# A change to a kernel

A Trainium2 kernel in raw Bass. Each change is traced through the code before it is run; then its result is given, and at the end why.

## The inputs

From the reference program:

~~~python
D_MODEL = 2048
BATCH = 1
SEQ = 256
DEPTH = 1
DEC_BATCH = 8
DEC_SEQ = 4
PAST_LEN = 256
PAGE_SIZE = 128
D_MIX = D_MODEL
CONV_CH = D_MIX // 2
CONV_W = 31
N_HEADS = 8
HEAD_DIM = (D_MIX - CONV_CH) // N_HEADS
ATT_W = N_HEADS * HEAD_DIM
ROT_DIM = HEAD_DIM // 4
ROPE_THETA = 500000.0
WINDOWS = (128, 512, 2048)
DILATIONS = (1, 4, 16)
Q_BLOCK = 128
WIN_MAX = max(WINDOWS)
ATT_SCALE = HEAD_DIM ** -0.5
IN_COLS = 2 * CONV_CH + 3 * ATT_W
N_ADA = 6
PEER_HEADS = 8
PEER_NKEYS = 128
PEER_DK = 128
PEER_TOPK = 16
N_EXPERTS = PEER_NKEYS * PEER_NKEYS
TOK_BLOCK = 128
EPS = 1e-6
kernel_name = 'hymba_conformer_dilated_peer_decode_step'
_drawn_inputs = setup_inputs
def setup_inputs(seed: int = 0) -> dict:
    key = jax.random.key(seed)
    ks = jax.random.split(key, 24)
    def nrm(k, shape, scale):
        return jax.random.normal(k, shape, jnp.float32) * scale
    lw = min(WIN_MAX, PAST_LEN)
    return {
        'x_prompt': nrm(ks[0], (BATCH, SEQ, D_MODEL), 1.0),
        'x_sample': nrm(ks[1], (DEC_BATCH, DEC_SEQ, D_MODEL), 1.0),
        'cache_k': nrm(ks[2], (DEPTH, DEC_BATCH, lw, N_HEADS, HEAD_DIM), 1.0),
        'cache_v': nrm(ks[3], (DEPTH, DEC_BATCH, lw, N_HEADS, HEAD_DIM), 1.0),
        'state_conv': nrm(ks[4], (DEPTH, DEC_BATCH, CONV_W - 1, CONV_CH), 0.5),
        'c_prompt': nrm(ks[5], (BATCH, D_MODEL), 1.0),
        'c_sample': nrm(ks[6], (DEC_BATCH, D_MODEL), 1.0),
        'w_ada': nrm(ks[7], (DEPTH, D_MODEL, N_ADA * D_MODEL), 0.1 * D_MODEL ** -0.5),
        'b_ada': nrm(ks[8], (DEPTH, N_ADA * D_MODEL), 0.01),
        'norm1_g': 1.0 + nrm(ks[9], (DEPTH, D_MODEL), 0.02),
        'w_in': nrm(ks[10], (DEPTH, D_MODEL, IN_COLS), D_MODEL ** -0.5),
        'conv_w': nrm(ks[11], (DEPTH, CONV_W, CONV_CH), CONV_W ** -0.5),
        'conv_b': nrm(ks[12], (DEPTH, CONV_CH), 0.01),
        'conv_ln_g': 1.0 + nrm(ks[13], (DEPTH, CONV_CH), 0.02),
        'conv_ln_b': nrm(ks[14], (DEPTH, CONV_CH), 0.01),
        'attn_out_g': 1.0 + nrm(ks[15], (DEPTH, N_HEADS, HEAD_DIM), 0.02),
        'w_out': nrm(ks[16], (DEPTH, D_MIX, D_MODEL), D_MIX ** -0.5),
        'norm2_g': 1.0 + nrm(ks[17], (DEPTH, D_MODEL), 0.02),
        'peer_wq': nrm(ks[18], (DEPTH, D_MODEL, PEER_HEADS * 2 * PEER_DK), D_MODEL ** -0.5),
        'peer_keys': nrm(ks[19], (DEPTH, PEER_HEADS, 2, PEER_NKEYS, PEER_DK), PEER_DK ** -0.5),
        'peer_u': nrm(ks[20], (DEPTH, N_EXPERTS, D_MODEL), D_MODEL ** -0.5),
        'peer_v': nrm(ks[21], (DEPTH, N_EXPERTS, D_MODEL), PEER_HEADS ** -0.5),
        'final_g': 1.0 + nrm(ks[22], (D_MODEL,), 0.02),
    }
def setup_inputs(seed=0):
    import zlib
    import numpy as np
    out = dict(_drawn_inputs(seed))
    spreads = {}
    factors = {'conv_b': 3.907,
     'conv_ln_g': 25.892,
     'conv_ln_b': 52.957,
     'final_g': 22.194,
     'attn_out_g': 18.397,
     'norm2_g': 14.639}
    for name, (base, spread) in spreads.items():
        noise = np.random.default_rng([zlib.crc32(name.encode()), seed]).standard_normal(out[name].shape)
        drawn = base * np.exp(spread * noise) if base else spread * noise
        out[name] = jnp.asarray(drawn.astype(out[name].dtype))
    for name, factor in factors.items():
        out[name] = (out[name] * factor).astype(out[name].dtype)
    return out
~~~

## The kernel

This version passes the check below. Parts that the changes do not touch are left out, as marked.

~~~python
from contextlib import ExitStack
import concourse.bass as bass
from concourse import mybir
F32 = mybir.dt.float32
F32R = mybir.dt.float32r
BF16 = mybir.dt.bfloat16
U32 = mybir.dt.uint32
ALU = mybir.AluOpType
ACT = mybir.ActivationFunctionType
AX_X = mybir.AxisListType.X
P = 128
D = 2048
KC = D // P
SEQ = 256
DB, DS = 8, 4
TS = DB * DS
T = SEQ + TS
NC = 1 + DB
# ... lines 19 to 24 left out
GW_P = HIST + SEQ
GW_S = HIST + DS
GW = GW_P + DB * GW_S
H = 8
E = 128
ROT = 32
SCALE = float(E) ** -0.5
EPS = 1e-6
N_ADA = 6
# ... lines 34 to 40 stand in the diff
NG = NK // GI
PP = GI // 2
AHEAD = 2 * GI
AHEAD_TOPK = 12
# ... lines 45 to 62 left out
Q_OUT = Q_QKV + 12
Q_WQ = Q_OUT + KC // 2
Q_PEER = Q_WQ + KC // 2
CW = 32
# ... lines 67 to 80 stand in the diff
def tokens_at(n):
    return [t for t in range(NGT) if token_unit(t) == n]
def batches_at(n, delay):
    return [i for i in range(NGT // 8) if spread_unit(8 * i + 7) + delay == n]
# ... lines 85 to 92 left out
ZB = TS + DS
# ... lines 94 to 107 left out
def layer_kernel(nc, xT_d, cT_d, glu0_d, w_ada_d, w_in_d, w_out_d, w_q_d, keys_d, u_d, v_d, u_rows, v_rows, ck_d, cv_d,
                 vecs_d, consts_d, masks_d, y_d, k_out, v_out, conv_out):
    spill_d = nc.dram_tensor("x1_spill", [P, KC * T], F32).ap()
    gates_d = nc.dram_tensor("gates", [TBLKS, P, NK * TB], F32).ap()
    base = [16512]
    def at(name, shape, dt, offset):
        return nc.alloc_sbuf_tensor_at(name, shape, dt, offset=offset)
# ... lines 115 to 128 left out
    x_at = base[0]
    xT = sb("xT", [P, KC, T])
    mods_at = base[0]
    mods = sb("mods", [P, N_ADA * KC, NC])
# ... lines 133 to 139 left out
    m_g5 = sb("m_g5", [P, KC, NC])
    tmp_s = sb("tmp_s", [P, 2, TS])
    small = sb("small", [P, 64])
    peer = base[0]
    c_wide = sb("c_wide", [P, KC, CW])
    ada_row = [sb(f"ada_row{b}", [P, 512]) for b in range(2)]
    zone = base[0]
# ... lines 147 to 161 left out
    pT_s = at("pT_s", [TS, P], F32, zone + 90752)
    o_row = at("o_row", [P, P], F32, zone + 74752)
    prod = at("prod", [P, TS, CONV_W], F32, zone + 67072)
    sig = at("sig", [P, T], F32, zone + 71040)
    cT = at("cT", [P, KC, NC], F32, zone + 74752)
    masks = at("masks", [P, M_N], F32, zone + 76288)
    zq = at("zq", [P, 4, DB * ZB], F32, zone + 84480)
# ... lines 169 to 174 left out
    zp = at("zp", [P, 2 * 4, DB * ZB], F32, act_hi_at + 18432)
# ... lines 176 to 201 left out
    gl_ahead = at("gl_ahead", [P, AHEAD, ND], F32, x_at)
    ahead_in = [at(f"ahead_in{k}", [P, UNIT], F32,
                   16512 + 4 * UNIT * k if k < 12 else peer + (24960, 29056, 59904, 89472)[k - 12]) for k in range(16)]
    ada_late = [at(f"ada_late{k}", [P, UNIT], F32, zone + offset) for k, offset in enumerate(
        (16384, 20480, 0, 4096, 8192, 12288, 54784, 58880, 62976, 71168, 86784, 67072))]
    w_first = [at(f"w_first{b}", [P, 2, 2, ND], F32R, peer + 3328 * b) for b in range(2)]
    w_rest = [at(f"w_rest{b}", [P, 2, 2, ND], F32R, peer + 6656 + 3328 * b) for b in range(PP - 1)]
    zs = [at(f"zs{b}", [P, 2, ND], F32, peer + 16640 + 1664 * b) for b in range(2)]
    gl = [at(f"gl{b}", [P, 2, ND], F32, peer + 19968 + 1664 * b) for b in range(2)]
    w_f = at("w_f", [P, 2, ND], F32, peer + 23296)
    acc = at("acc", [P, KC, 2, ND], F32, peer + 24960)
# ... lines 213 to 220 stand in the diff
    y_kept = [at(f"y_kept{b}", [P, 4, P], F32, peer + 92544 + 2048 * b) for b in range(2)]
    x2 = at("x2", [P, KC, T], F32, peer + 51584)
    y_new = at("y_new", [P, KC, NGT], F32, peer + 76160)
    one1 = [at(f"one1_{b}", [P, 8, NK], F32, peer + 4096 * b) for b in range(2)]
# ... lines 225 to 231 stand in the diff
    small_at = mods_at + 4 * N_ADA * KC * NC + 4 * V_CW
    idx = at("idx", [P, NGT], U32, small_at)
    hid_s = at("hid_s", [P, NGT], F32, small_at + 384)
    w_s = at("w_s", [P, NGT], F32, small_at + 768)
    w_col = [at(f"w_col{b}", [P, TS], F32, rs_at + 256 + 128 * b) for b in range(2)]
    e_f = at("e_f", [P, NGT], F32, rs_at + 512)
    fin = at("fin", [P, KC, T], F32, x_at)
    assert zone + 91264 <= nc.sbuf_usable_end
    ident, ones = consts[:, K_ID:K_ID + P], consts[:, K_ONE:K_ONE + P]
    iota = consts[:, K_IOTA:K_IOTA + NK]
    with ExitStack() as ctx:
        def sem(name):
            return ctx.enter_context(nc.semaphore(name))
        zb = ctx.enter_context(nc.psum_tensor("zb", [P, 4, 512], F32))
        vb = ctx.enter_context(nc.psum_tensor("vb", [P, 4, 512], F32))
# ... lines 247 to 330 left out
        qp_copied = sem("qp_copied")
# ... lines 332 to 344 left out
        g2_out = [sem(f"g2_out{b}") for b in range(2)]
# ... lines 346 to 353 left out
        hs_turned = sem("hs_turned")
        hs_copied = sem("hs_copied")
        hs_split = sem("hs_split")
# ... lines 357 to 366 left out
        token_used = sem("token_used")
        ys_copied = sem("ys_copied")
        ys_turned = sem("ys_turned")
        x1_in = sem("x1_in")
# ... lines 371 to 375 left out
        dve_step = sem("dve_step")
# ... lines 377 to 400 left out
        def split_hi(act, q, s):
# ... lines 402 to 407 left out
            act.activation(hi[s][:, :], raw[4 * (q % 2) + s], ACT.Copy).then_inc(hi_ready, 1)
# ... lines 409 to 448 left out
        def project(pe, q, parity, tile, after=None):
            for s in range(4):
                bank = 2 * parity + s // 2
# ... lines 452 to 557 left out
        def _(pool):
# ... lines 559 to 561 left out
            pool.tensor_tensor(sq[:, :, :], xT[:, :, :], xT[:, :, :], ALU.mult).then_inc(sq_ready, 1)
            pool.wait_ge(vecs_in, 16)
            pool.wait_ge(mods_ready, ADA_FIRST + 2)
            with pool.Fori(0, CT) as ct:
                pool.wait_ge(glu_ready, ct + 2)
                row = glu[:, bass.ds(ct, 1), GW_P:GW]
                window = bass.AP(row.tensor, row.offset, [list(row.ap[0]), [GW_S, DB], [1, DS], [1, CONV_W]])
                taps = vecs[:, bass.ds(V_CW + CONV_W * ct, CONV_W)]
                taps = bass.AP(taps.tensor, taps.offset, [list(taps.ap[0]), [0, DB], [0, DS], [1, CONV_W]])
                out = prod[:, :, :].rearrange("p (b s) w -> p b s w", b=DB)
                pool.tensor_tensor(out, window, taps, ALU.mult).then_inc(prod_step, 1)
                for k, n in enumerate((16, 8, 4, 2)):
# ... lines 574 to 578 left out
                pool.tensor_tensor(conv_y[:, bass.ds(ct, 1), SEQ:T].rearrange("p c t -> p t c"), prod[:, :, 0:1],
# ... lines 580 to 582 left out
            pool.dma_start(conv_out, glu[:, :, SEQ:GW]).then_inc(hist_out, 16)
            def spread_q(g):
                pool.tensor_copy(zq[:, :, :].rearrange("p h (b x) -> p h b x", x=ZB)[:, :, :, 0:DS],
                                 qkvT[:, 4 * g:4 * g + 4, SEQ:T].rearrange("p h (b s) -> p h b s", b=DB)) \
# ... lines 587 to 611 left out
            spread_q(1)
            for n in range(20, 32):
                load_cache(n)
            pool.wait_ge(h_split, 2)
# ... lines 616 to 622 stand in the diff
                pool.tensor_copy(twice[i][:, :, :, :], tokens.unsqueeze(2).to_broadcast([P, KC, 2, NT])) \
                    .then_inc(twice_ready, 1)
            def gather(dst, rows_d, t, done):
                pool.indirect_dma_start(out=dst[:, :], out_offset=None, in_=rows_d,
                                        in_offset=bass.IndirectOffsetOnAxis(ap=idx[:, t:t + 1], axis=0)) \
                    .then_inc(done, 16)
            def load_gates(g):
                src = gates_d[:, :, GI * TB * g:GI * TB * (g + 1)].rearrange("b p x -> p b x")
# ... lines 631 to 638 stand in the diff
                for t in range(8 - ON_POOL, 8):
                    c = 8 * g + t
                    last = pool.tensor_scalar(one1[g % 2][:, t, :], iota, i1T[:, c:c + 1], gT[:, c:c + 1],
                                              ALU.is_equal, ALU.mult)
# ... lines 643 to 645 left out
            keep_block(TBLKS - 1)
            for b in range(2):
                pool.wait_ge(g2_out[b], 16 * ((TBLKS + 1 - b) // 2))
# ... lines 649 to 659 left out
            for g in range(1, NG - 1):
# ... lines 661 to 663 left out
                for n in range(32 * (g - 2), 32 * (g - 1)):
# ... lines 665 to 668 left out
                    for t in spreads_at(n):
                        if t + 2 < NGT:
                            pool.wait_ge(dots_done, t + 1)
                            gather(ug[t % 2], u_rows, t + 2, ug_in[t % 2])
                    for t in tokens_at(n):
                        if t + 2 < NGT:
                            pool.wait_ge(token_used, t + 1)
                            gather(vg[t % 2], v_rows, t + 2, vg_in[t % 2])
            pool.wait_ge(token_used, NGT)
# ... lines 678 to 682 left out
        def _(act):
# ... lines 684 to 708 left out
            act.activation(c_wide[:, :, 0:NC], cT[:, :, :], ACT.Silu).then_inc(silu_done, 1)
            def ada_out(n, b):
                act.wait_ge(row_turned, n + 1)
                act.wait_ge(ada_used, 8 * n + 8)
                act.activation(ada_row[b][:, :], vb[:, 1 + b, :], ACT.Copy).then_inc(row_copied, 1)
            def first_tile(n, b):
                ada_out(n, b)
            def normed_hi(c, done, scale, shift):
# ... lines 717 to 722 left out
                act.activation(act_hi[:, 4 * c:4 * c + 4, :], hF[:, 4 * c:4 * c + 4, :], ACT.Copy).then_inc(h_hi, 1)
# ... lines 724 to 768 left out
            def probs_out(p):
# ... lines 770 to 772 left out
                act.activation(pT[p % 2][:, :], vb[:, 2, 0:384], ACT.Copy).then_inc(pT_ready, 1)
            def sample_probs_out(g):
# ... lines 775 to 781 left out
                act.activation(pT_s[:, :], zb[0:TS, 3, 256:384], ACT.Copy).then_inc(zp_ready, 1)
            def head_out(p):
                act.wait_ge(o_ready, p + 1)
                act.activation(oT[:, p, 0:SEQ], vb[:, 3, 0:256], ACT.Copy).then_inc(o_copied, 1)
            def sample_rows(g):
                act.wait_ge(o_rows, g + 1)
                act.activation(o_row[:, :], zb[:, 3, 384:512], ACT.Copy).then_inc(o_rows_copied, 1)
            def sample_heads_out(g):
                act.wait_ge(so_ready, g + 1)
                act.activation(oT[:, 4 * g:4 * g + 4, SEQ:T], zb[:, 3, 384:512].rearrange("p (h t) -> p h t", h=4),
                               ACT.Copy).then_inc(so_copied, 1)
# ... lines 793 to 799 left out
            def v_rows(g):
# ... lines 801 to 803 left out
                bank = vb[:, 3, :] if g in (0, 5) else zb[:, g - 1, :]
                act.activation(v_tok[0:n, tile, 512 * half:512 * half + 512], bank[0:n, :], ACT.Copy) \
                    .then_inc(v_copied, 1)
            for j in range(12):
# ... lines 808 to 814 left out
                act.activation(qkvT[:, 2 * j:2 * j + 2, :], pair, ACT.Copy).then_inc(qkv_evac, 1)
# ... lines 816 to 852 left out
            act.activation(act_hi[:, 0:CT, :], conv_y[:, :, :], ACT.Copy).then_inc(h_hi, 1)
# ... lines 854 to 865 left out
            act.activation(sq_at[:, :, SEQ:T], oT[:, :, SEQ:T], ACT.Square).then_inc(o_sq, 1)
            act.activation(head_rows[:, :, :], ident[0:H, 0:H].unsqueeze(2).to_broadcast([H, H, P]), ACT.Copy)
# ... lines 868 to 870 left out
            for half in range(2):
                split_hi(act, Q_OUT + 1, half)
                act.wait_ge(o_normed, half + 1)
                act.activation(act_hi[:, CT + 4 * half:CT + 4 * half + 4, :], oT[:, 4 * half:4 * half + 4, :], ACT.Copy) \
# ... lines 875 to 878 left out
            def last_mods(k):
                n, b = ADA_BEFORE + ADA_MIXER + k, k % 2
                act.wait_ge(row_turned, n + 3)
                for c in range(4):
                    last = act.activation(m_g5[:, 4 * k + c, :], vb[:, 3, 64 * b + NC * c:64 * b + NC * c + NC],
# ... lines 884 to 909 left out
            def score_copy(j):
# ... lines 911 to 913 left out
                act.activation(s_q[j % 2][:, :, :], vb[:, j % 2, :].rearrange("p (k d) -> p k d", k=4), ACT.Copy) \
                    .then_inc(s_copied, 1)
            for j in range(KC // 2):
                b = j % 2
                if j == 2:
                    act.wait_ge(spilled, 16)
# ... lines 920 to 928 stand in the diff
                    act.wait_ge(unit_used, 4 * Q_PEER + 4)
# ... lines 930 to 935 stand in the diff
                    score_copy(1)
            score_copy(KC // 2 - 1)
            act.activation(s_s[:, :, :], vb[:, 3, :].rearrange("p (k d) -> p k d", k=4), ACT.Copy).then_inc(s_copied, 1)
            def gate_exp(tt):
# ... lines 940 to 942 left out
            def picks_out(tt):
                t0, n = TOK_TILES[tt]
                act.wait_ge(picks_turned, tt + 1)
                for c, dst in enumerate((i1T, i2T, gT)):
                    act.activation(dst[:, t0:t0 + n], zb[:, 2, c * P:c * P + n], ACT.Copy) \
                        .then_inc(picks_copied, 1)
            def ahead_out(i):
                act.wait_ge(ahead_used, 2 * i + 2)
                act.activation(gl_ahead[:, i, :], zb[:, i % 2, 0:ND], ACT.Gelu).then_inc(ahead_gelu, 1)
# ... lines 952 to 966 left out
            ahead_out(AHEAD_TOPK - 1)
            def round_w(e, pp, par):
                out = w_first[par] if pp == 0 else w_rest[pp - 1]
                act.wait_ge(w_mid, e + 1)
# ... lines 971 to 977 stand in the diff
                    rows = vb[:, 2 * k:2 * k + 2, :].rearrange("p a (t i) -> p (a t) i", t=4)
                    out = stage[b][:, :, 8 * k:8 * k + 8].rearrange("p i t -> p t i")
                    kept = G_first[:, :, blk, :].rearrange("p b (i t) -> p b i t", t=TB)[:, :, :, 8 * k:8 * k + 8]
                    firsts = act.activation(kept, rows[:, :, 0:2 * GI].rearrange("p t (b i) -> p b i t", b=2), ACT.Copy)
                    if g == G_GROUPS - 1:
                        firsts.then_inc(first_kept, 1)
                        round_w(0, 0, 0)
                    act.activation(out, rows, ACT.Copy).then_inc(g_copied, 1)
                    if g in ahead_ends:
                        ahead_out(AHEAD_TOPK + ahead_ends.index(g))
# ... lines 988 to 994 stand in the diff
                b = p % 2
                act.wait_ge(z_sum, 2 * p + 2)
                act.activation(gl[b][:, :, :], zs[b][:, :, :], ACT.Gelu).then_inc(gelu_done, 1)
            def weigh_hi(g, pp, par):
# ... lines 999 to 1002 left out
                act.activation(out[:, :, 0, :], w_f[:, :, :], ACT.Copy).then_inc(w_hi_done, 1)
            def keep_sums():
                act.activation(ys[:, :], vb[:, 2, :], ACT.Copy).then_inc(ys_copied, 1)
            def beside(n):
# ... lines 1007 to 1009 left out
                for i, t in enumerate(BATCH_ENDS):
                    if n == token_unit(t) + 1:
                        act.wait_ge(token_used, t + 1)
                        keep_sums()
                    if i < 2 and n == token_unit(t) + 3:
                        act.wait_ge(ys_turned, i + 1)
                        act.activation(y_kept[i][:, :, :].rearrange("p k t -> p (k t)"), vb[:, 2, :], ACT.Copy) \
# ... lines 1017 to 1079 left out
        def _(pe):
# ... lines 1081 to 1089 left out
            def ada_quad(slots, n, b, part):
# ... lines 1091 to 1093 left out
                for s in range(4):
# ... lines 1095 to 1097 left out
                    for j in range(2):
                        k = 2 * u + j
                        rows = out[CW * (k % 4):CW * (k % 4) + CW, :]
# ... lines 1101 to 1165 left out
            def turn_values(g):
# ... lines 1167 to 1170 left out
                bank = vb[:, 3, :] if g in (0, 5) else zb[:, g - 1, :]
# ... lines 1172 to 1202 left out
            def sample_turn(g):
# ... lines 1204 to 1209 left out
                pe.transpose(zb[0:TS, 3, 256:384], ex_s[:, 256:288], ident).then_inc(s_turned, 1)
# ... lines 1211 to 1239 left out
            def turn_sample_rows(g):
                pe.wait_ge(o_rows_copied, g + 1)
                pe.transpose(zb[:, 3, 384:512], o_row[:, :], ident).then_inc(so_ready, 1)
# ... lines 1243 to 1347 left out
            def key_scores(j):
                pe.wait_ge(qp_copied, j + 1)
                if j >= 2:
                    pe.wait_ge(s_copied, j - 1)
                for hp in range(2 * j, 2 * j + 2):
# ... lines 1353 to 1356 left out
                    last = pe.matmul(vb[TS * (hp // 4):TS * (hp // 4) + TS, 3, NK * (hp % 4):NK * (hp % 4) + NK],
                                     qpT[:, hp, SEQ:T], keysT[:, hp, :], start=True, stop=True)
# ... lines 1359 to 1363 left out
                if quarter == 0:
                    late_half(15)
            turn_row(ADA_TILES - 1, 1)
            pe.wait_ge(h_split, 3)
# ... lines 1368 to 1390 stand in the diff
            key_scores(KC // 2 - 1)
            def turn_picks(tt):
                n, groups = TOK_TILES[tt][1], H // TOPK_HEADS[tt]
                m = P // groups
# ... lines 1395 to 1397 left out
                for c in range(3):
                    for g in range(groups):
                        rows = slice(n * g, n * g + n)
                        last = pe.matmul(zb[m * g:m * g + m, 2, c * P:c * P + n], picks[rows, c, 0:m],
                                         ident[rows, rows], start=True, stop=True)
                last.then_inc(picks_turned, 1)
            def ahead(c):
# ... lines 1405 to 1412 left out
                done = pe.matmul(zb[:, i % 2, 0:ND], ahead_in[ahead_slot(u)][:, P * (c % 8):P * (c % 8) + P],
                                 hF[:, k, 0:ND], start=(k == 0), stop=(k == KC - 1))
# ... lines 1415 to 1450 left out
            def u_quad(q, p, pp, n=None, ahead_banks=False):
                for s in range(4):
# ... lines 1453 to 1459 left out
                    for j in range(8):
                        k = 8 * (s % 2) + j
                        w_h, w_l = hi[s][:, j * P:(j + 1) * P], lo[4 * (q % 2) + s][:, j * P:(j + 1) * P]
                        if k == KC - 1:
                            pe.matmul(out[:, 0:ND], w_l, act_hl[:, k, 0, 0:ND], start=False, stop=False)
                        last = pe.matmul(out[:, 0:2 * ND], w_h, act_hl[:, k, :, 0:ND], start=(k == 0), stop=(k == KC - 1))
                        if k < KC - 1:
                            last = pe.matmul(out[:, 0:ND], w_l, act_hl[:, k, 0, 0:ND], start=False, stop=False)
# ... lines 1468 to 1470 left out
            def v_blocks(q, c, par, out, e0, e1):
                s = c % 4
                for e in range(e0, e1):
                    v_h, v_l = hi[s][:, P * e:P * e + P], lo[4 * (q % 2) + s][:, P * e:P * e + P]
                    w = w_first[par] if e < 2 else w_rest[e // 2 - 1]
                    if e == GI - 1:
                        pe.matmul(out[:, 0:ND], v_l, w[:, e % 2, 0, :], start=False, stop=False)
                    last = pe.matmul(out[:, 0:2 * ND], v_h, w[:, e % 2, :, :], start=(e == 0), stop=(e == GI - 1))
                    if e < GI - 1:
                        last = pe.matmul(out[:, 0:ND], v_l, w[:, e % 2, 0, :], start=False, stop=False)
                return last
            def v_unit(q, g, c, par):
                if g < 2:
                    pe.wait_ge(vb_free, KC * g + c + 1)
                else:
                    wait_bank(v_slot(g, c))
                pe.wait_ge(lo_ready, 4 * q + c % 4 + 5)
# ... lines 1488 to 1499 stand in the diff
                                     start=True, stop=True)
                last.then_inc(spread, 1)
            def value_token(t):
                b = t % 2
                if t and t % TS == 0:
                    pe.wait_ge(ys_kept, t // TS)
                pe.wait_ge(w_col_ready, t + 1)
                pe.wait_ge(vg_in[b], 8 * (t - b) + 16)
                for j in range(4):
                    last = pe.matmul(vb[TS * j:TS * j + TS, 2, :], w_col[b][:, :], vg[b][:, 512 * j:512 * j + 512],
                                     start=(t % TS == 0), stop=(t in BATCH_ENDS))
                last.then_inc(token_used, 1)
            def turn_sums(i):
                pe.wait_ge(ys_copied, i + 1)
                for kk in range(4):
                    last = pe.transpose(vb[:, 2, P * kk:P * kk + P], ys[:, P * kk:P * kk + P], ident)
                last.then_inc(ys_turned, 1)
            def beside(n):
# ... lines 1518 to 1521 left out
                for i, t in enumerate(BATCH_ENDS):
                    if n == token_unit(t) + 2:
# ... lines 1524 to 1549 left out
            for c in range(4):
                pe.wait_ge(dots_done, NGT)
                pe.wait_ge(lo_ready, 4 * q + c + 5)
                v_blocks(q, c, 1, zb[:, c, :], 0, GI - 2)
            pe.wait_ge(w_ready, PP * NG)
            for c in range(4):
                v_blocks(q, c, 1, zb[:, c, :], GI - 2, GI).then_inc(unit_used, 1)
            for c in range(4, KC):
                pe.wait_ge(vb_free, KC * (NG - 1) + c - 1)
                pe.wait_ge(lo_ready, 4 * (q + c // 4) + c % 4 + 5)
                v_blocks(q + c // 4, c, 1, zb[:, c % 4, :], 0, GI).then_inc(unit_used, 1)
# ... lines 1561 to 1569 left out
        def _(dve):
            steps = [0]
            def mark(ins):
                steps[0] += 1
                return ins.then_inc(dve_step, 1)
# ... lines 1575 to 1676 left out
            def convolve(n0, n1):
                for n in range(n0, n1):
# ... lines 1679 to 1685 left out
                    else:
                        dve.wait_ge(conv_step, n - turn + 1)
                        dve.scalar_tensor_tensor(out, window, tap, out, ALU.mult, ALU.add).then_inc(conv_step, 1)
            for j in range(CT):
# ... lines 1690 to 1694 left out
                dve.tensor_tensor(row[:, :, HIST:GW_P], zb[:, 2 * b:2 * b + 1, 0:SEQ],
                                  sig[:, 0:SEQ].unsqueeze(1), ALU.mult).then_inc(z_half, 1)
# ... lines 1697 to 1708 left out
            def rope(head):
# ... lines 1710 to 1714 left out
                dve.tensor_tensor(r, vb[0:ROT, 0, 0:T], sin, ALU.mult).then_inc(rope_step, 1)
                dve.tensor_tensor(row, row, cos, ALU.mult).then_inc(rope_step, 1)
                dve.wait_ge(rope_step, 2 * head + 2)
                dve.tensor_tensor(row, row, r, ALU.add).then_inc(rope_done, 1)
            def front(p):
# ... lines 1720 to 1722 left out
                dve.scalar_tensor_tensor(sc[p % 2][:, :], vb[:, p % 2, 0:384], SCALE, masks[:, M_P:M_P + 384],
                                         ALU.mult, ALU.add).then_inc(masked, 1)
# ... lines 1725 to 1737 left out
            def sample_front(g):
# ... lines 1739 to 1741 left out
                dve.scalar_tensor_tensor(sc_s[:, :], zb[:, 2, 0:PAST + TS], SCALE, masks[:, M_S:M_S + PAST + TS],
                                         ALU.mult, ALU.add).then_inc(s_masked, 1)
# ... lines 1744 to 1796 left out
            dve.tensor_tensor(conv_y[:, :, :], conv_y[:, :, :], over(rs[:, :], CT), ALU.mult).then_inc(ln_z, 1)
# ... lines 1798 to 1821 left out
            def residual(j, b, used):
                dve.wait_ge(unit_used, used)
                for t in range(2):
                    gate = m_g2[:, bass.ds(2 * j + t, 1), 0]
                    x = xT[:, bass.ds(2 * j + t, 1), 0:SEQ]
                    dve.scalar_tensor_tensor(x, zb[:, 2 * b + t:2 * b + t + 1, 0:SEQ], gate, x, ALU.mult, ALU.add)
                dve.wait_ge(x1_tile, j + 1)
                for t in range(2):
                    gate = m_g2[:, bass.ds(2 * j + t, 1), 1:NC].rearrange("p k b -> p (k b)")
                    last = dve.tensor_tensor(tmp_s[:, t, :].rearrange("p (b s) -> p b s", b=DB),
                                             zb[:, 2 * b + t, SEQ:T].rearrange("p (b s) -> p b s", b=DB),
                                             gate.unsqueeze(2).to_broadcast([P, DB, DS]), ALU.mult)
# ... lines 1834 to 1836 left out
                x = xT[:, bass.ds(2 * j, 2), SEQ:T]
# ... lines 1838 to 1856 left out
            for c in range(4):
                ks = slice(4 * c, 4 * c + 4)
                mark(dve.tensor_tensor(hF[:, ks, :], xT[:, ks, :], over(rs[:, :], 4), ALU.mult))
# ... lines 1860 to 1864 left out
            def best_rows(rows, src, k):
                for r, row in rows:
                    mark(dve.max(sv[:, row, 0:8], src[:, r, :]))
                settle()
                for r, row in rows:
# ... lines 1870 to 1873 left out
                for r, row in rows:
                    mark(dve.max(sv[:, row, 8:16], s_work[:, r, :]))
                settle()
                for r, row in rows:
                    mark(dve.max_index(si_u[:, row, 8:16], sv[:, row, 8:16], s_work[:, r, :]))
                settle()
            def best_keys(j):
# ... lines 1881 to 1886 stand in the diff
                    best_keys(1)
                if j == 2:
                    sides = ident.rearrange("p (j s t) -> p s j t", j=4, s=2)
                    mark(dve.tensor_tensor(pick_tail[:, :, :], sides[:, 1], sides[:, 0], ALU.subtract))
                    settle()
                    mark(dve.tensor_reduce(lo_rows[:, :], pick_tail[:, :, :].bitcast(F32).rearrange("p j t -> p (j t)"),
                                           AX_X, ALU.max))
                    settle()
                    for b2 in range(2):
                        dve.wait_ge(hs_copied, b2 + 1)
# ... lines 1897 to 1906 stand in the diff
                dve.sem_inc(z_free, 2)
            for j in range(KC // 2 - 2, KC // 2):
                best_keys(j)
            dve.wait_ge(s_copied, KC // 2 + 1)
            best_rows([(r, 32 + r) for r in range(4)], s_s, KC // 2)
            mark(dve.tensor_copy(io16[:, :], consts[:, K_IO16:K_IO16 + TOPK]))
            for tt, hn in enumerate(TOPK_HEADS):
# ... lines 1914 to 1916 left out
                mark(dve.tensor_tensor(cand[:, 0:hn, 0:16], first[:, :, 0:1].to_broadcast([P, hn, TOPK]), second, ALU.add))
                mark(dve.tensor_tensor(cand[:, 0:hn, 16:72].rearrange("n h (a b) -> n h a b", a=7),
                                       first[:, :, 1:8].unsqueeze(3).to_broadcast([P, hn, 7, 8]),
                                       second[:, :, 0:8].unsqueeze(2).to_broadcast([P, hn, 7, 8]), ALU.add))
                mark(dve.tensor_tensor(cand[:, 0:hn, 72:80], first[:, :, 8:16], second[:, :, 0:1].to_broadcast([P, hn, 8]),
# ... lines 1922 to 1937 left out
                dve.tensor_tensor(g_exp[:, 0:hn, :], fv[:, 0:hn, :], fv[:, 0:hn, 0:1].to_broadcast([P, hn, TOPK]),
                                  ALU.subtract).then_inc(gate_in, 1)
# ... lines 1940 to 1947 left out
                mark(dve.scalar_tensor_tensor(f_9[:, 0:n], f_t[:, 0:n], 9.0, f_r[:, 0:n], ALU.is_equal, ALU.mult))
                mark(dve.tensor_scalar(f_0[:, 0:n], f_t[:, 0:n], 1.0, 0.0, ALU.subtract, ALU.max))
                mark(dve.tensor_scalar(f_8[:, 0:n], f_t[:, 0:n], 1.0, 8.0, ALU.is_equal, ALU.mult))
# ... lines 1951 to 1954 left out
                mark(dve.tensor_tensor(f_b[:, 0:n], f_8[:, 0:n], f_9[:, 0:n], ALU.subtract))
# ... lines 1956 to 1978 left out
            mark(dve.tensor_scalar(m_g5[:, :, :], m_g5[:, :, :], 1.0, None, ALU.add))
            dve.wait_ge(picks_copied, 3 * 3)
            mark(dve.scalar_tensor_tensor(e_f[:, :], i1T[:, ND:T], float(NK), i2T[:, ND:T], ALU.mult, ALU.add))
            settle()
            dve.tensor_copy(idx[:, :], e_f[:, :]).then_inc(idx_ready, 1)
            for g in range(G_GROUPS):
                b = g % 2
                dve.wait_ge(g_ready, g + 1)
                for t in range(8 - ON_POOL):
                    c = 8 * g + t
                    dve.tensor_scalar(one1[b][:, t, :], iota, i1T[:, c:c + 1], gT[:, c:c + 1], ALU.is_equal, ALU.mult)
                dve.tensor_tensor(one2[b][:, :, :], over(iota, 8),
                                  i2T[:, 8 * g:8 * g + 8].unsqueeze(2).to_broadcast([P, 8, NK]),
                                  ALU.is_equal).then_inc(one_ready, 1)
            def add_halves(q, p, e):
                dve.wait_ge(unit_used, 4 * q + 2 * e + 6)
                halves = z_bank(p, e)[:, 0:2 * ND].rearrange("p (h t) -> p t h", h=2)
                dve.tensor_reduce(zs[p % 2][:, e, :], halves, AX_X, ALU.add).then_inc(z_sum, 1)
            def weigh(e, pp, par, gates_wait):
# ... lines 1998 to 2002 left out
                else:
                    values, gates = gl[pp % 2][:, :, :], Gb[par]
# ... lines 2005 to 2009 left out
                gates = gates[:, :, 2 * TB * pp:2 * TB * pp + 2 * TB].rearrange("p b (e t) -> p e b t", e=2)
                dve.tensor_tensor(w_f[:, :, :].rearrange("p e (b t) -> p e b t", t=TB),
                                  values.rearrange("p e (b t) -> p e b t", t=TB), gates, ALU.mult).then_inc(w_mid, 1)
            def weigh_lo(e, pp, par):
                out = w_first[par] if pp == 0 else w_rest[pp - 1]
                dve.wait_ge(w_hi_done, e + 1)
                dve.tensor_tensor(out[:, :, 1, :], w_f[:, :, :], out[:, :, 0, :].bitcast(F32), ALU.subtract) \
                    .then_inc(w_ready, 1)
            def dot(t):
# ... lines 2019 to 2021 left out
                dve.tensor_tensor_reduce(ug[b][:, :], ug[b][:, :], zb[:, :, :].rearrange("p j x -> p (j x)"), 1.0, 0.0,
                                         ALU.mult, ALU.add, hid_s[:, t:t + 1]).then_inc(dots_done, 1)
            def column(t):
# ... lines 2025 to 2027 left out
                dve.tensor_scalar(w_col[t % 2][:, :], iota[:, 0:TS], consts[:, K_IOTA + t % TS:K_IOTA + t % TS + 1],
                                  w_s[:, t:t + 1], ALU.is_equal, ALU.mult).then_inc(w_col_ready, 1)
            def residual_gathered():
                dve.wait_ge(ys_turned, 3)
# ... lines 2032 to 2047 stand in the diff
                for t in spreads_at(n):
                    dot(t)
                for i in batches_at(n, 6):
                    dve.wait_ge(hid_gelu, i + 1)
                    dve.tensor_tensor(w_s[:, 8 * i:8 * i + 8], hid_s[:, 8 * i:8 * i + 8],
                                      gT[:, ND + 8 * i:ND + 8 * i + 8], ALU.mult).then_inc(w_s_ready, 1)
                for t in tokens_at(n + 2):
                    column(t)
                if n == token_unit(NGT - 1) + 14:
                    residual_gathered()
                if LAST_QUADS <= n < LAST_QUADS + 8:
                    k = 2 * (n - LAST_QUADS)
                    mark(dve.tensor_tensor(acc[:, k:k + 2, 0, :], acc[:, k:k + 2, 0, :], acc[:, k:k + 2, 1, :], ALU.add))
                if n >= LAST_QUADS + 8:
                    settle()
                    for k in range(4 * (n - LAST_QUADS - 8), 4 * (n - LAST_QUADS - 7)):
                        mark(dve.scalar_tensor_tensor(x2[:, k, 0:ND], acc[:, k, 0, :], m_g5[:, k, 0:1], x2[:, k, 0:ND],
                                                      ALU.mult, ALU.add))
# ... lines 2066 to 2074 left out
            def add_sums(q, g, c):
                dve.wait_ge(unit_used, 4 * q + c % 4 + 5)
                sums = v_bank(g, c)[:, 0:2 * ND].rearrange("p (h t) -> p h t", h=2)
# ... lines 2078 to 2092 left out
            dve.wait_ge(g2_out[1], 16 * (TBLKS // 2))
# ... lines 2094 to 2159 left out
            for k in range(4):
                dve.wait_ge(fin_scaled, k + 1)
                rows = fin[:, 4 * k:4 * k + 4, :]
                dve.tensor_tensor(rows, rows, over(rs[:, :], 4), ALU.mult).then_inc(y_ready, 1)
_OUTS = [("y", (P, KC, T)), ("k", (P, H, T)), ("v", (P, H, T)), ("conv", (P, CT, GW - SEQ))]
def kernel(**a):
# ... lines 2166 to 2190 left out
    for at, v in ((V_G1, a["norm1_g"]), (V_G2, a["norm2_g"]), (V_GF, a["final_g"]), (V_LNG, a["conv_ln_g"]),
                  (V_LNB, a["conv_ln_b"]), (V_CB, a["conv_b"]), (V_AG, a["attn_out_g"]), (V_ADA, b_ada)):
# ... lines 2193 to 2199 left out
    consts[:, K_SEL:K_SEL + NC] = np.tile(np.eye(CW, NC), (P // CW, 1))
# ... lines 2201 to 2213 left out
    for at, m in ((M_P, prompt), (M_S, sample)):
# ... lines 2215 to 2245 left out
~~~

## The check

Each version is built for the chip and then run in the instruction-level simulator with its race detector on. The run must end, and the outputs must be finite and agree with the reference within bounds. A version can fail by a data race, a semaphore race, a deadlock, NaN or inf, wrong values, a read of memory that it has not written, or a refusal by the build. The simulator fills memory that was never written with NaN and refuses most reads of bytes that still belong to an earlier tile.

## Change 1, to the kernel above

~~~diff
--- before.py
+++ after.py
@@ -34,7 +34,7 @@
 TOPK = 16
 NK = 128
 TB = 16
-ND = 208
+ND = 192
 NGT = T - ND
 TBLKS = ND // TB
 GI = 8
@@ -67,14 +67,12 @@
 KV_PAIRS = 3 * H // 2
 G_GROUPS = ND // 8
 AHEAD_BESIDE_G = KC * (AHEAD - AHEAD_TOPK)
-NR = 64
-NT = NGT - NR
-ROWS = 2 * NR
+NT = 16
 BATCH_ENDS = (TS - 1, 2 * TS - 1, NGT - 1)
 def spread_unit(t):
-    return 14 * t // 3 - 20
+    return 4 * t - 20
 def token_unit(t):
-    return spread_unit(t + 9)
+    return spread_unit(t + 10)
 LAST_QUADS = 32 * (NG - 3) - 12
 def spreads_at(n):
     return [t for t in range(NGT) if spread_unit(t) == n]
@@ -213,8 +211,9 @@
     ug = [at(f"ug{b}", [P, D], F32, peer + 51584 + 8192 * b) for b in range(2)]
     vg = [at(f"vg{b}", [P, D], F32, peer + 76160 + 8192 * b) for b in range(2)]
     h_rows = [at(f"h_rows{b}", [P, 2, 512], F32R, (x_at + 14336, peer + 67968)[b]) for b in range(2)]
-    h_tail = at("h_tail", [P, 512], F32R, peer + 72064)
-    twice = [at(f"twice{i}", [P, KC, 2, NT], F32, zone + 45568 + 2048 * i if i < 4 else peer + 74112) for i in range(5)]
+    h_tail = [at(f"h_tail{b}", [P, 512], F32R, (peer + 72064, x_at + 12288)[b]) for b in range(2)]
+    twice = [at(f"twice{i}", [P, KC, 2, NT], F32, zone + 45568 + 2048 * i if i < 4 else (peer + 74112, peer + 72064)[i - 4])
+             for i in range(6)]
     pick_tail = at("pick_tail", [P, 4, NT], F32R, peer + 97024)
     lo_rows = at("lo_rows", [P, 1], F32, peer + 97280)
     ys = at("ys", [P, 512], F32, peer + 74112)
@@ -225,7 +224,7 @@
     one2 = [at(f"one2_{b}", [P, 8, NK], F32, peer + 8192 + 4096 * b) for b in range(2)]
     stage = [at(f"stage{b}", [P, NK, TB], F32, peer + (51712, 16640)[b]) for b in range(2)]
     G_first = at("G_first", [P, 2, TBLKS, GI * TB], F32, peer + 76160)
-    Gb = [at(f"Gb{b}", [P, TBLKS, GI * TB], F32, x_at + 6656 * b) for b in range(2)]
+    Gb = [at(f"Gb{b}", [P, TBLKS, GI * TB], F32, x_at + 6144 * b) for b in range(2)]
     i1T = at("i1T", [P, T], F32, mods_at)
     i2T = at("i2T", [P, T], F32, mods_at + 4 * T)
     gT = at("gT", [P, T], F32, mods_at + 8 * T)
@@ -616,7 +615,7 @@
             pool.dma_start(keysT[:, :, :], keys_d).then_inc(keys_in, 16)
             pool.wait_ge(h_split, 3)
             pool.dma_start(spill_d, xT[:, :, :].rearrange("p k t -> p (k t)")).then_inc(spilled, 16)
-            for i in range(5):
+            for i in range(6):
                 if i == 4:
                     pool.wait_ge(hs_turned, 1)
                 tokens = hF[:, :, ND + NT * i:ND + NT * i + NT]
@@ -631,8 +630,8 @@
                 pool.dma_start(Gb[g % 2][:, :, :], src).then_inc(gates_in[g % 2], 16)
             def keep_block(blk):
                 pool.wait_ge(g_copied, 2 * blk + 4)
-                pool.dma_start(gates_d[blk], stage[blk % 2][:, :, :].rearrange("p i t -> p (i t)")) \
-                    .then_inc(g2_out[blk % 2], 16)
+                b = (blk + 1) % 2
+                pool.dma_start(gates_d[blk], stage[b][:, :, :].rearrange("p i t -> p (i t)")).then_inc(g2_out[b], 16)
             pool.wait_ge(picks_copied, 3 * 3)
             for g in range(G_GROUPS):
                 pool.wait_ge(g_ready, g + 1)
@@ -920,9 +919,6 @@
                     act.wait_ge(hs_turned, 1)
                     for b2 in range(2):
                         act.activation(h_rows[b2][:, :, :], vb[:, 2 * b2:2 * b2 + 2, :], ACT.Copy).then_inc(hs_copied, 1)
-                if j == 3:
-                    act.wait_ge(hs_turned, 2)
-                    act.activation(h_tail[:, :], vb[:, 2, :], ACT.Copy).then_inc(hs_copied, 1)
                 if j < KC // 2 - 1:
                     next_hi(Q_WQ, j)
                 else:
@@ -930,6 +926,10 @@
                 if j == 1:
                     last_mods(3)
                 act.activation(qpT[:, 2 * j:2 * j + 2, :], zb[:, 2 * b:2 * b + 2, 0:T], ACT.Copy).then_inc(qp_copied, 1)
+                if j == 2:
+                    act.wait_ge(hs_turned, 2)
+                    for b2 in range(2):
+                        act.activation(h_tail[b2][:, :], zb[:, 2 + b2, :], ACT.Copy).then_inc(hs_copied, 1)
                 if j >= 2:
                     score_copy(j - 2 if j == 2 else j - 1)
                 if j == 2:
@@ -971,7 +971,7 @@
                 act.activation(out[:, :, 0, :], w_f[:, :, :], ACT.Copy).then_inc(w_hi_done, 1)
             def gate_block(blk, b, first):
                 if not first:
-                    act.wait_ge(g2_out[b], 8 * blk - 8 * b)
+                    act.wait_ge(g2_out[b], 16 * (blk // 2))
                 for k in range(2):
                     g = 2 * blk + k
                     act.wait_ge(g_ready, g + 3)
@@ -988,7 +988,7 @@
             ahead_ends = [min(g for g in range(G_GROUPS) if AHEAD_BESIDE_G * (g + 1) // G_GROUPS >= KC * (n + 1))
                           for n in range(AHEAD - AHEAD_TOPK)]
             for blk in range(TBLKS):
-                gate_block(blk, blk % 2, blk < 2)
+                gate_block(blk, (blk + 1) % 2, blk < 2)
                 if TBLKS - 5 <= blk < TBLKS - 1:
                     split_hi(act, Q_PEER, blk - TBLKS + 5)
             def gelu(p):
@@ -1368,23 +1368,27 @@
             open_quad(pe, Q_WQ, 1, 2 * (CT + 12 + KC // 2))
             pe.wait_ge(h_ready, 8)
             pe.wait_ge(mods_ready, ADA_TILES + 2)
-            def turn_tokens(i, bank):
+            def turn_tokens(i, out):
                 pe.wait_ge(twice_ready, i + 1)
                 for kk in range(4):
                     for j in range(4):
                         both = twice[i][:, 4 * j + kk, :, :].rearrange("p s t -> p (s t)")
-                        last = pe.matmul(vb[2 * NT * j:2 * NT * j + 2 * NT, bank, P * kk:P * kk + P], both, ident,
+                        last = pe.matmul(out[2 * NT * j:2 * NT * j + 2 * NT, P * kk:P * kk + P], both, ident,
                                          start=True, stop=True)
                 return last
             for i in range(4):
-                last = turn_tokens(i, i)
+                last = turn_tokens(i, vb[:, i, :])
             last.then_inc(hs_turned, 1)
             pe.wait_ge(keys_in, 16)
             q_pair(2)
+            pe.wait_ge(qp_copied, 2)
+            for i in range(4, 6):
+                last = turn_tokens(i, zb[:, i - 2, :])
+            last.then_inc(hs_turned, 1)
             pe.wait_ge(hs_split, 2)
-            turn_tokens(4, 2).then_inc(hs_turned, 1)
             key_scores(0)
             key_scores(1)
+            pe.wait_ge(hs_split, 4)
             for j in range(3, KC // 2):
                 q_pair(j)
                 key_scores(j - 1)
@@ -1488,12 +1492,11 @@
                 v_blocks(q, c, par, v_bank(g, c), 0, GI).then_inc(unit_used, 1)
             def spread_token(t):
                 if t == 0:
-                    pe.wait_ge(hs_split, 3)
                     pe.wait_ge(z_sum, 4)
                 else:
                     pe.wait_ge(dots_done, t)
                 i, tt = t // NT, t % NT
-                rows = h_rows[i // 2][:, i % 2, :] if i < 4 else h_tail[:, :]
+                rows = h_rows[i // 2][:, i % 2, :] if i < 4 else h_tail[i - 4][:, :]
                 for j in range(4):
                     strip = slice(TS * j, TS * j + TS)
                     last = pe.matmul(zb[:, j, :], pick_tail[strip, j, tt:tt + 1].to_broadcast([TS, P]), rows[strip, :],
@@ -1881,6 +1884,12 @@
                 dve.wait_ge(s_copied, j + 1)
                 best_rows([(r, 16 * (r // 2) + 2 * j + r % 2) for r in range(4)], s_q[j % 2], j)
             for j in range(KC // 2):
+                if j == 3:
+                    for b2 in range(2):
+                        dve.wait_ge(hs_copied, 3 + b2)
+                        rows = h_tail[b2][:, :]
+                        dve.scalar_tensor_tensor(rows, zb[:, 2 + b2, :], lo_rows[:, 0:1], rows.bitcast(F32),
+                                                 ALU.mult, ALU.subtract).then_inc(hs_split, 1)
                 if j >= 3:
                     best_keys(j - 3 if j == 3 else j - 2)
                 if j == 3:
@@ -1897,10 +1906,6 @@
                         rows = h_rows[b2][:, :, :]
                         dve.scalar_tensor_tensor(rows, vb[:, 2 * b2:2 * b2 + 2, :], lo_rows[:, 0:1], rows.bitcast(F32),
                                                  ALU.mult, ALU.subtract).then_inc(hs_split, 1)
-                if j == 3:
-                    dve.wait_ge(hs_copied, 3)
-                    dve.scalar_tensor_tensor(h_tail[:, :], vb[:, 2, :], lo_rows[:, 0:1], h_tail[:, :].bitcast(F32),
-                                             ALU.mult, ALU.subtract).then_inc(hs_split, 1)
                 if j < KC // 2 - 1:
                     next_lo(Q_WQ, j)
                 dve.wait_ge(qp_copied, j + 1)
@@ -2032,16 +2037,14 @@
                 dve.wait_ge(x1_in, 16)
                 for j in range(4):
                     out = y_new[:, 4 * j:4 * j + 4, :]
-                    for i, n in enumerate((TS, SEQ - ND - TS)):
-                        mark(dve.tensor_tensor(out[:, :, TS * i:TS * i + n], y_kept[i][:, :, TS * j:TS * j + n],
-                                               m_g5[:, 4 * j:4 * j + 4, 0:1].to_broadcast([P, 4, n]), ALU.mult))
-                    last = vb[:, 2, :].rearrange("p (k t) -> p k t", k=4)
-                    for i, y in enumerate((y_kept[1][:, :, TS * j + NT:TS * j + TS], last[:, :, TS * j:TS * j + NT])):
-                        gate = m_g5[:, 4 * j:4 * j + 4, 1 + DB // 2 * i:1 + DB // 2 * i + DB // 2]
-                        at_t = SEQ - ND + NT * i
-                        mark(dve.tensor_tensor(out[:, :, at_t:at_t + NT].rearrange("p k (b s) -> p k b s", s=DS),
-                                               y.rearrange("p k (b s) -> p k b s", s=DS),
-                                               gate.unsqueeze(3).to_broadcast([P, 4, DB // 2, DS]), ALU.mult))
+                    for i in range(2):
+                        mark(dve.tensor_tensor(out[:, :, TS * i:TS * i + TS], y_kept[i][:, :, TS * j:TS * j + TS],
+                                               m_g5[:, 4 * j:4 * j + 4, 0:1].to_broadcast([P, 4, TS]), ALU.mult))
+                    last = vb[:, 2, :].rearrange("p (k t) -> p k t", k=4)[:, :, TS * j:TS * j + TS]
+                    mark(dve.tensor_tensor(out[:, :, 2 * TS:NGT].rearrange("p k (b s) -> p k b s", s=DS),
+                                           last.rearrange("p k (b s) -> p k b s", s=DS),
+                                           m_g5[:, 4 * j:4 * j + 4, 1:NC].unsqueeze(3).to_broadcast([P, 4, DB, DS]),
+                                           ALU.mult))
                 settle()
                 mark(dve.tensor_tensor(x2[:, :, ND:T], x2[:, :, ND:T], y_new[:, :, :], ALU.add))
             def beside(n):
~~~

### Trace

**Step 1: the hunks.**
- ND 208 to 192: NGT = 288-192 = 96, TBLKS = 12, G_GROUPS = 24.
- NT fixed at 16; `spread_unit(t)` becomes 4t-20, `token_unit(t)` becomes `spread_unit(t + 10)` = 4t+20.
- `h_tail` doubles (second at x_at+12288); `twice` gains a sixth tile at peer+72064. `Gb` stride becomes 6144.
- Pool: six `twice` tiles; `keep_block` uses stage `(blk + 1) % 2`.
- ACT: the `h_tail` copy moves to j == 2 and reads zb banks 2 and 3; the `g2_out` wait is rewritten; `gate_block` parity flips.
- PE: tiles 4 and 5 are turned into zb banks 2 and 3; waits on `qp_copied` 2 and `hs_split` 4 are added; the `hs_split` 3 wait goes.
- DVE: the `h_tail` split moves to the head of j == 3; `residual_gathered` is simplified.

**Step 2: space.** `gl_ahead` is 16*192*4 = 12288 bytes from x_at, and two `Gb` of 12*128*4 = 6144 end at the same place. `h_tail[1]` fills x_at+12288 to 14336, where `h_rows[0]` starts. `xT` held these bytes; ACT passes `act.wait_ge(spilled, 16)` at j == 2 before writing. No clash among the printed tiles.

**Step 3: `twice[5]`.** It covers peer+72064 to 74112. c_wide and the two ada_rows take 6144 bytes, so this is about zone+65920 to 67968, inside `ada_late[8]` and `[11]`. Pool writes tile 5 after `pool.wait_ge(hs_turned, 1)`. The tiles are read by PE's ada matmuls, issued before the turns, and the Trainium skill's TensorE page states that matmuls finish in program order, so that wait covers the reads. `h_tail[0]` takes the same bytes: ACT writes it after `hs_turned` 2, which tile 5's last matmul raises. Closed. Tokens for i = 5 are 272 to 287, in bounds.

**Step 4: zb banks 2 and 3.** Pair 1 sits there. `pe.wait_ge(qp_copied, 2)` means ACT has copied pairs 0 and 1, while q_pair(2) uses banks 0 and 1. Turns 4 and 5 then write banks 2 and 3 in four 32-partition quadrants, each matmul start and stop. ACT copies them after `hs_turned` 2; DVE reads bank 2 after `hs_copied` 3 and bank 3 after 4, so ACT and DVE are never in one bank together. q_pair(3) reuses the banks after `pe.wait_ge(hs_split, 4)`, which is 2 from `h_rows` plus 2 from `h_tail`. That also replaces the removed `hs_split` 3 wait in `spread_token`.

**Step 5: is there a cycle?** PE's `hs_split` 4 needs DVE's j == 3 head, which needs DVE's j == 2 `qp_copied` 3. ACT raises that before its wait for `hs_turned` 2. `hs_turned` 2 needs `twice_ready` 6, which needs only `hs_turned` 1. ACT's score_copy(0) and (1) need key_scores(0) and (1), issued after `hs_split` 2 and before 4. DVE raises `hs_split` 2 at j == 2. The bodies of next_hi and next_lo are left out, but the printed chain has no cycle.

**Step 6: stages.** Block 0 uses stage[1], block 1 stage[0], block 11 stage[0]. For blk 2 the wait is 16*(2//2) = 16 on g2_out[1], raised by block 0. For blk 3 it is 16 on g2_out[0], from block 1. For blk 11 it is 80, from blocks 1, 3, 5, 7 and 9. The final waits are 16*(13//2) = 96 for b = 0 and 16*(12//2) = 96 for b = 1, six stores each. DVE's `g2_out[1]` wait is 96 too. stage[1] (peer+16640 to 24832) is now written first; its earlier occupants are left out, though ACT's write follows one_ready and g_ready, hence DVE's top-k work.

**Step 7: token schedule, early and middle.** Spreads run at n = -20, -16, ... 360. Batch i's `w_s` comes at 32i+14, and its first column at token_unit(8i)-2 = 32i+18, so later. Batch end 31: unit 144, kept at 145, turned at 146, copied at 147; token 32 at 148 waits for `ys_kept` 1. A lag of one unit from ACT to PE matches 145 to 146. End 63 gives 272 to 275, and token 64 comes at 276. Rows t//16 reach 5, which selects `h_tail[1]`.

**Step 8: residual shapes.** Batches 0 and 1 are tokens 192 to 255, all prompt, and take gate column 0. Batch 2 is 32 sample tokens, read as 8 by 4 with gates 1:NC, eight columns. `last` is the only PSUM operand. Legal and right.

**Step 9: token schedule, end.** NG = 128/8 = 16, so LAST_QUADS = 32*13-12 = 404. DVE's beside calls `residual_gathered()` at `n == token_unit(NGT - 1) + 14`. Before: token_unit(79) = 14*88//3-20 = 390, so 404. Now: token_unit(95) = 400, so 414. The last unit with x2 work is 415, so it is still called. What depended on it running at 404?

It contains `dve.wait_ge(x1_in, 16)`, the wait for the DMA that brings the spilled x1 back into `x2`. From n = 412, `if n >= LAST_QUADS + 8` runs `settle()` and `dve.scalar_tensor_tensor(x2[:, k, 0:ND], acc..., m_g5..., x2[:, k, 0:ND], ...)`, reading and writing `x2`. At 412 it handles k = 0 to 3, at 413 k = 4 to 7. Both now come before 414.

The whole of `residual_gathered` and the head of beside are printed; between `def beside(n)` and these updates stand only dot, the hid_gelu wait with its w_s product, column, the residual call and acc sums. None but the residual call, which now comes at 414, waits on `x1_in`. `settle()` follows DVE's own steps through `mark`. The left-out lines 2066 to 2074 come after. The DMA's issuer is left out; x2 overlaps ug and `h_rows[1]`, so the load cannot precede the last spread at unit 360. The DMA page gives only the full completion semaphore as proof that data landed. The updates for k = 0 to 7 therefore have no printed order against the x1 DMA's write.

**Step 11: weighing.** Buffers, banks and counts close. The remaining fault is the x2 update at n = 412 and 413 ahead of the only printed `x1_in` wait. Twelve units after the last token the load has probably landed, so values may be right, but the accesses are unordered on every schedule and the race detector should report them. The forecast is a data race on x2; the reservation is an `x1_in` wait elsewhere in the left-out lines.

Verdict before the run: it fails with a data race (chance of passing: 10 in 100).

### Result

The version failed with a data race.

~~~text
RaceCondition: Single-core race (core 0)
READ(x2_219) without proper synchronization with prior op WRITE(x2_219) that updates x1_in to 16, but this READ only waited on x1_in >= 0. The prior op is SDMA packets on SWDGE queue 0 (qPoolDynamic) engines 0,1,2,3,4,5,6,7,8,9,10,11,12,13,14,15 (#255 on engine 0).
Prior Instruction I-2144 :  PL DMACopy wait:S[token_used]>=96 out=[dt.float32@x2_219_set:[[4608, 128], [1, 4608]]] in=[dt.float32@x1_spill_set:[[4608, 128], [1, 4608]]] queue=qPoolDynamic mode=Copy oob_is_err=True cce_op=AluOpType.bypass single_packet=False ant_dge_precooked=False  update:S[x1_in]+=16
Current Instruction I-24613 : DVE TensorScalarPtr wait:S[dve_step]>=292 out=[dt.float32@x2_219_set:[[4608, 128], [1, 192]]] in=[dt.float32@acc_199_set:[[6144, 128], [1, 192]], dt.float32@m_g5_74_set:[[144, 128], [1, 1]], dt.float32@x2_219_set:[[4608, 128], [1, 192]]] op0=AluOpType.mult reverse0=False op1=AluOpType.add reverse1=False apply_transpose=False is_tensor_scalar_addr=False is_scalar_tensor_tensor=True is_tensor_tensor_scan=False negate_second_output=False  update:S[dve_step]++1
~~~

## Trying a fix

Steps 9 and 10 found it: the message's WRITE is the `x1_in` load into `x2`, and its DVE READ at `x1_in` >= 0 is the unit 412 update. `residual_gathered` must precede `LAST_QUADS + 8`; moving its call also restores the old order of the two `x2` updates.

~~~diff
--- before.py
+++ after.py
@@ -2057,5 +2057,5 @@
                 for t in tokens_at(n + 2):
                     column(t)
-                if n == token_unit(NGT - 1) + 14:
+                if n == LAST_QUADS + 7:
                     residual_gathered()
                 if LAST_QUADS <= n < LAST_QUADS + 8:
~~~

The call moves from unit 414 to 411, so DVE passes `x1_in` 16 before its first `x2` access at 412. Token 95 is at 400 and its sums are turned at 402, nine units earlier. The risk is a wait cycle if Pool's left-out unit loads need later DVE work before Pool issues the load; the original call stood at 404, so 411 is likely safe. A fault hidden behind this race remains possible. Chance of passing: 86 in 100.

The patched version passed the check.

The pass confirms that the call at 411 puts the `x1_in` wait ahead of the updates and closes no wait cycle in the simulator; the patched version was not run on a chip. It cures the fault and keeps the whole pacing change. The forecast's "first `x2` access at 412" is false: `residual_gathered` itself updates `x2[:, :, ND:T]` at 411, after its wait. The try's "must precede `LAST_QUADS + 8`" is too strict: `beside` makes the call above the updates, so a call at unit 412 would also put the wait ahead of them. Its remark on Pool's unit loads guesses at left-out lines.

## Why change 1 failed

A wait orders nothing that its engine issued before it, so here, with no other wait for the load ahead of the updates, the helper that holds `dve.wait_ge(x1_in, 16)` has to run before the first `x2` update of unit `LAST_QUADS + 8`. In the first kernel nothing but the call's unit, 404, gave that order: one bound follows the last token, the other follows NG, and no line ties them.

On a chip the DMA page gives only the full completion semaphore as proof that data landed, so nothing guarantees the update reads x1 or survives the load. Whether timing would hide this is not run.

The trace in hindsight. The forecast was right. Step 9 decided it by recomputing the call's unit and setting it against the first updates. Step 10 looked for another `x1_in` wait and found none in the printed lines; the message's "only waited on x1_in >= 0" settles that reservation, at least for I-24613. The message also shows the issuer that Step 10 left open: I-2144 on the Pool queue, waiting for `token_used` 96.

Steps 9 and 10, which decide the forecast, hold. Step 6 is inexact in saying that the earlier occupants of `stage[1]` are left out: by the arithmetic of Step 3, the printed `ada_late[0]`, `ada_late[4]` and `ada_late[5]` lie over its bytes, and PE reads them before the turns. Step 5 rested on the left-out bodies of `next_hi` and `next_lo`, and Step 6 on any further occupants in the left-out lines; the patched version, whose only difference is the call's unit, passed with both unchanged.

To carry over. When a change alters a token count or pacing that fixes the unit at which a helper runs, recompute that unit against every fixed-unit consumer: here the helper also held the only printed wait for the DMA into `x2`.
